# A change to a kernel

A Trainium2 kernel in Tile. Each change is traced through the code before it is run; then its result is given, and at the end why.

## The inputs

From the reference program:

~~~python
D_MODEL = 1024
BATCH = 1
SEQ = 2048
DEPTH = 1
CTX_LEN = 256
GRID_W = 64
N_HEADS = 8
HEAD_DIM = 64
D_ATT = N_HEADS * HEAD_DIM
WIN_ROWS_MAX = 8
WIN_COLS = 16
D_CONV = 512
CONV_WIDTH = 31
N_GROUPS = 4
EXPERTS_PER_GROUP = 8
N_EXPERTS = N_GROUPS * EXPERTS_PER_GROUP
TOP_K_IN_GROUP = 2
D_EXPERT = 512
MOE_BLOCK = 128
NORM_EPS = 1e-6
NEG_INF = -1e30
Q0 = 0
K0 = Q0 + D_ATT
V0 = K0 + D_ATT
GLU0 = V0 + D_ATT
GA0 = GLU0 + 2 * D_CONV
GB0 = GA0 + D_MODEL
D_IN = GB0 + D_MODEL
kernel_name = "hybrid_natten_conformer_hmoe_dit"
_drawn_inputs = setup_inputs
def setup_inputs(seed: int = 0) -> dict:
    key = jax.random.key(seed)
    ks = jax.random.split(key, 25)
    L, D = DEPTH, D_MODEL
    def nrm(k, shape, s):
        return jax.random.normal(k, shape, jnp.float32) * s
    return {
        "x": nrm(ks[0], (BATCH, SEQ, D), 1.0),
        "c": nrm(ks[1], (BATCH, D), 1.0),
        "ctx": nrm(ks[2], (BATCH, CTX_LEN, D), 1.0),
        "c_ctx": nrm(ks[3], (D,), 1.0),
        "w_mod": nrm(ks[4], (L, D, 6 * D), 0.5 * D ** -0.5),
        "b_mod": nrm(ks[5], (L, 6 * D), 0.01),
        "norm_mix": 1.0 + nrm(ks[6], (L, D), 0.02),
        "w_in": nrm(ks[7], (L, D, D_IN), D ** -0.5),
        "rpb": nrm(ks[8], (L, N_HEADS, 2 * WIN_ROWS_MAX - 1, 2 * WIN_COLS - 1), 0.1),
        "w_att_out": nrm(ks[9], (L, D_ATT, D), D_ATT ** -0.5),
        "conv_w": nrm(ks[10], (L, CONV_WIDTH, D_CONV), CONV_WIDTH ** -0.5),
        "conv_b": nrm(ks[11], (L, D_CONV), 0.01),
        "conv_ln_g": 1.0 + nrm(ks[12], (L, D_CONV), 0.02),
        "conv_ln_b": nrm(ks[13], (L, D_CONV), 0.01),
        "w_conv_out": nrm(ks[14], (L, D_CONV, D), D_CONV ** -0.5),
        "w_o": nrm(ks[15], (L, D, D), D ** -0.5),
        "norm_ffn": 1.0 + nrm(ks[16], (L, D), 0.02),
        "w_router_group": nrm(ks[17], (L, D, N_GROUPS), D ** -0.5),
        "b_router_group": nrm(ks[18], (L, N_GROUPS), 0.01),
        "w_router_expert": nrm(ks[19], (L, D, N_EXPERTS), D ** -0.5),
        "b_router_expert": nrm(ks[20], (L, N_EXPERTS), 0.01),
        "w_exp_gate": nrm(ks[21], (L, N_EXPERTS, D, D_EXPERT), D ** -0.5),
        "w_exp_up": nrm(ks[22], (L, N_EXPERTS, D, D_EXPERT), D ** -0.5),
        "w_exp_down": nrm(ks[23], (L, N_EXPERTS, D_EXPERT, D), D_EXPERT ** -0.5),
        "final_norm": 1.0 + nrm(ks[24], (D,), 0.02),
    }
def setup_inputs(seed=0):
    import zlib
    import numpy as np
    out = dict(_drawn_inputs(seed))
    spreads = {}
    factors = {'ctx': 3.399,
     'b_mod': 5.087,
     'norm_mix': 8.0,
     'rpb': 8.0,
     'conv_b': 8.0,
     'conv_ln_g': 8.0,
     'conv_ln_b': 8.0,
     'norm_ffn': 4.938,
     'b_router_group': 8.0,
     'b_router_expert': 8.0,
     'final_norm': 2.852}
    for name, (base, spread) in spreads.items():
        noise = np.random.default_rng([zlib.crc32(name.encode()), seed]).standard_normal(out[name].shape)
        drawn = base * np.exp(spread * noise) if base else spread * noise
        out[name] = __import__('jax').numpy.asarray(drawn.astype(out[name].dtype))
    for name, factor in factors.items():
        out[name] = (out[name] * factor).astype(out[name].dtype)
    return out
~~~

## The kernel

This version passes the check below. Parts that the changes do not touch are left out, as marked.

~~~python
from contextlib import ExitStack
import concourse.bass as bass
import concourse.tile as tile
from concourse import mybir
F32 = mybir.dt.float32
F32R = mybir.dt.float32r
BF16 = mybir.dt.bfloat16
I32 = mybir.dt.int32
AF = mybir.ActivationFunctionType
OP = mybir.AluOpType
AX = mybir.AxisListType
PSUM = bass.MemoryType.PSUM
DRAM = bass.MemoryType.DRAM
S, D, CTX = 2048, 1024, 256
H, HD = 8, 64
NE, DE = 32, 512
NCH, CW = 4, 512
CT, NT = 256, 2
# ... lines 19 to 25 stand in the diff
WR = (0, 4, 12, 20)
WC = (0, 8, 24, 32)
SKL = 23 * 64 + 8 * 64
TAPS = 31
PAD = 128
EPS = 1e-6
BIG = 1e30
def _f(ap):
    return ap.bitcast(F32)
class Net:
    def __init__(self, ctx, tc, I, out, scratch):
        self.ctx, self.tc, self.nc = ctx, tc, tc.nc
        self.I, self.out, self.scratch = I, out, scratch
        nc = tc.nc
        self.V, self.A, self.P, self.T, self.SY = nc.vector, nc.scalar, nc.gpsimd, nc.tensor, nc.sync
# ... lines 41 to 53 stand in the diff
        V.tensor_scalar(out=r, in0=r, scalar1=-0.5, scalar2=1.5, op0=OP.mult, op1=OP.add)
        V.tensor_tensor(out=y, in0=y, in1=r, op=OP.mult)
        return y
    def rstd_v(self, tiles, ss, scale):
        V = self.V
        a, t, y = tiles
        V.tensor_scalar(out=a, in0=ss, scalar1=scale, scalar2=EPS, op0=OP.mult, op1=OP.add)
        V.tensor_scalar(out=t.bitcast(I32), in0=a.bitcast(I32), scalar1=1, scalar2=None, op0=OP.arith_shift_right)
        V.tensor_scalar(out=y.bitcast(I32), in0=t.bitcast(I32), scalar1=-1, scalar2=0x5F3759DF, op0=OP.mult, op1=OP.add)
        V.tensor_scalar(out=a, in0=a, scalar1=-0.5, scalar2=None, op0=OP.mult)
        for _ in range(3):
            V.tensor_tensor(out=t, in0=y, in1=y, op=OP.mult)
            V.tensor_tensor(out=t, in0=t, in1=a, op=OP.mult)
            V.scalar_tensor_tensor(out=y, in0=t, scalar=1.5, in1=y, op0=OP.add, op1=OP.mult)
        return y
    def constants(self):
        ctx, tc, V, P, SY, I = self.ctx, self.tc, self.V, self.P, self.SY, self.I
        cp = self.cp = ctx.enter_context(tc.tile_pool(name="const", bufs=1))
        diff = cp.tile([128, 128], F32, name="diff")
        P.iota(diff, pattern=[[1, 128]], base=0, channel_multiplier=-1, allow_small_or_imprecise_dtypes=True)
        self.ident = cp.tile([128, 128], F32, name="ident")
        V.tensor_scalar(out=self.ident, in0=diff, scalar1=0.0, scalar2=None, op0=OP.is_equal)
        self.tri = cp.tile([128, 128], BF16, name="tri")
        V.tensor_scalar(out=self.tri, in0=diff, scalar1=0.0, scalar2=None, op0=OP.is_gt)
        self.ones = cp.tile([128, 128], BF16, name="ones")
        V.memset(self.ones, 1.0)
        self.mod = cp.tile([128, 48], F32, name="mod")
        self.modc = cp.tile([128, 16], F32, name="modc")
        self.small = {}
        for n, w in (("norm_mix", 8), ("norm_ffn", 8), ("conv_b", 4), ("conv_ln_g", 4), ("conv_ln_b", 4),
                     ("b_mod", 48)):
            t = cp.tile([128, w], F32, name=n)
            self.nc.scalar.dma_start(out=t, in_=I[n])
            self.small[n] = t
        t = cp.tile([128, 4, TAPS], F32, name="conv_w")
        self.nc.scalar.dma_start(out=t, in_=I["conv_w"])
        self.small["conv_w"] = t
    def mod_first(self, pool, pp, tp, between):
        V, A, P, T, SY, I = self.V, self.A, self.P, self.T, self.SY, self.I
        sl = pool.tile([128, 8, 2], F32, name="sl")
        SY.dma_start(out=sl, in_=I["cc_t"])
        A.activation(out=sl, in_=sl, func=AF.Silu)
# ... lines 96 to 99 left out
        for half in range(2):
# ... lines 101 to 113 left out
            A.activation(out=m[:, 2 * half, :], in_=q[0], func=AF.Copy)
# ... lines 115 to 120 left out
    def stage_a(self, wcp):
        ctx, tc, nc = self.ctx, self.tc, self.nc
        V, A, P, T, SY, I = self.V, self.A, self.P, self.T, self.SY, self.I
        sc = self.scratch
        self.q_s = sc("q_s", [2, 4, 128, S], F32)
# ... lines 126 to 128 left out
        self.ga_s = sc("ga_s", [8, 128, S], F32)
        self.gb_s = sc("gb_s", [8, 128, S], F32)
        self.y_s = sc("y_s", [4, 128, S], F32)
# ... lines 132 to 138 left out
        xp = sx.enter_context(tc.tile_pool(name="x", bufs=2, side="right"))
# ... lines 140 to 143 left out
        def load_w(m, stage=None):
# ... lines 145 to 148 left out
            A.activation(out=h, in_=f, func=AF.Copy)
            P.tensor_tensor(out=l, in0=f, in1=_f(h), op=OP.subtract)
            return h, l
        def scale_chunk(xs):
            for t in range(0, len(xs), 2):
                ss = xp.tile([128, 2], F32, name="ss", bufs=4)
                for i in range(2):
                    j = jkp.tile([128, D], F32, name="junk")
                    A.activation(out=j, in_=xs[t + i], func=AF.Square, accum_out=ss[:, i:i + 1])
                r = self.rstd(xp, ss, 2, 1.0 / D)
                for i in range(2):
                    V.tensor_scalar(out=xs[t + i], in0=xs[t + i], scalar1=r[:, i:i + 1], scalar2=None, op0=OP.mult)
        wp = st.enter_context(tc.tile_pool(name="w", bufs=2))
        with tc.tile_pool(name="mod", bufs=1) as mp:
# ... lines 163 to 175 left out
        def ab(key, m):
            bm = small["b_mod"]
            a = self.cp.tile([128, 8], F32, name="a1" + key)
            b = self.cp.tile([128, 8], F32, name="b1" + key)
# ... lines 180 to 183 left out
        def load_chunk(c, q=P):
            src, nt = (I["x"], 4) if c < NCH else (I["ctx"], 2)
            base = c * 4 if c < NCH else 0
            xs = [xp.tile([128, D], F32, name="xt", bufs=XB) for _ in range(nt)]
            for t, x in enumerate(xs):
                q.dma_start(out=x, in_=src[(base + t) * 128:(base + t + 1) * 128, :])
            return xs
        def norm_chunk(c, loaded):
            xs, nt = loaded, len(loaded)
            a1, b1 = AB["x" if c < NCH else "c"]
            w = nt * 128
            def step(k):
                p = tpp.tile([128, CW], F32, name="tp")
                for t in range(nt):
                    T.transpose(p[:, t * 128:(t + 1) * 128], xs[t][:, k * 128:(k + 1) * 128], ident)
                f = xp.tile([128, CW], F32, name="hf")
                A.activation(out=f[:, :w], in_=p[:, :w], func=AF.Identity, scale=a1[:, k:k + 1], bias=b1[:, k:k + 1])
# ... lines 201 to 213 left out
        def do_qk(dst, i, w, c, scale, aside=()):
# ... lines 215 to 217 left out
            if scale == 1.0:
                self.split(h[:, :n], l[:, :n], p)
            else:
                A.activation(out=h[:, :n], in_=p, func=AF.Copy, scale=scale)
                V.scalar_tensor_tensor(out=l[:, :n], in0=p, scalar=scale, in1=_f(h[:, :n]), op0=OP.mult, op1=OP.subtract)
# ... lines 223 to 225 left out
                rows = lambda x: _f(x).rearrange("p (r j c) -> p r j c", r=8, j=4)
                A.activation(out=blocks(hb), in_=rows(h), func=AF.Copy)
                P.tensor_copy(out=blocks(lb), in_=rows(l))
                h, l = hb, lb
            f = (lambda t: t) if scale != 1.0 else _f
            SY.dma_start(out=dst[0, i, :, c * CW:c * CW + n], in_=f(h[:, :n]))
            SY.dma_start(out=dst[1, i, :, c * CW:c * CW + n], in_=f(l[:, :n]))
        def do_v(i, w, c):
            p, n = project(w, c)
            nt = n // 128
            f = xp.tile([128, CW], F32, name="hf")
            A.activation(out=f[:, :n], in_=p, func=AF.Copy)
            q = tpp.tile([128, CW], F32, name="tp")
            for t in range(nt):
                T.transpose(q[:, t * 128:(t + 1) * 128], f[:, t * 128:(t + 1) * 128], ident)
            o = xp.tile([128, 4, 2, 128], F32R, name="vs")
            q4 = q.rearrange("p (t h d) -> p t h d", t=4, h=2)[:, :nt]
            self.split(o[:, :nt, :, 0:64], o[:, :nt, :, 64:128], q4)
            for hh in range(2):
                SY.dma_start(out=self.v_s[2 * i + hh, c * CW:c * CW + n, :].rearrange("(t p) d -> p t d", p=128),
                             in_=_f(o[:, :nt, hh, :]))
# ... lines 247 to 251 left out
        def conv_block(i, u):
            acc = up.tile([128, S], F32, name="cacc")
            cw = small["conv_w"]
            def tap(t):
                if t == 0:
                    V.tensor_scalar(out=acc, in0=u[:, 0:S], scalar1=cw[:, i, 0:1], scalar2=small["conv_b"][:, i:i + 1],
                                    op0=OP.mult, op1=OP.add)
                else:
                    V.scalar_tensor_tensor(out=acc, in0=u[:, t:t + S], scalar=cw[:, i, t:t + 1], in1=acc,
# ... lines 261 to 297 left out
        xp = s3.enter_context(tc.tile_pool(name="v", bufs=2, side="right"))
# ... lines 299 to 310 left out
        for i in range(4):
            u = up.tile([128, S + 30], F32, name="u")
            V.memset(u[:, 0:15], 0.0)
            V.memset(u[:, S + 15:S + 30], 0.0)
# ... lines 315 to 323 left out
        def windows(h, j):
            t = self.v_s[h, 0:S].rearrange("(m r c) d -> r c m d", m=8, r=4, c=64)
# ... lines 326 to 353 left out
    def conv_norm(self, p, tp):
        V, A, T, SY = self.V, self.A, self.T, self.SY
        ident, small = self.ident, self.small
        z_s = self.z_s = self.scratch("z_s", [4, 128, S], F32)
        steps = []
        def chunk(c):
# ... lines 360 to 374 left out
            def norm():
                mv = X["mv"]
                r = self.rstd(p, mv[:, :, 1], 4, 1.0)
# ... lines 378 to 381 left out
            def swish(i):
# ... lines 383 to 386 left out
                A.activation(out=z, in_=q, func=AF.Silu, scale=small["conv_ln_g"][:, i:i + 1],
                             bias=small["conv_ln_b"][:, i:i + 1])
                SY.dma_start(out=z_s[i, :, cs], in_=z)
            steps.append(load)
            steps.extend([lambda t=t: stats(t) for t in range(4)])
            steps.append(norm)
            steps.extend([lambda i=i: swish(i) for i in range(4)])
        for c in range(NCH):
            chunk(c)
        return steps
    def conv_weights(self, p):
        A, P, SY, I = self.A, self.P, self.SY, self.I
        self.w_conv = []
        raw = self.conv_raw = lambda: p.tile([128, 4, CT], F32, name="raw", bufs=2)
        for k in range(4):
# ... lines 402 to 406 left out
            A.activation(out=h, in_=f, func=AF.Copy)
# ... lines 408 to 411 left out
    def conv_parts(self, p, f):
        zh = p.tile([128, 4, CT], F32R, name="zh")
        zl = p.tile([128, 4, CT], F32R, name="zl")
        self.A.activation(out=zh, in_=f, func=AF.Copy)
        self.P.tensor_tensor(out=zl, in0=f, in1=_f(zh), op=OP.subtract)
# ... lines 417 to 421 left out
    def stage_conv(self, between):
        tc = self.tc
        V, A, P, T, SY = self.V, self.A, self.P, self.T, self.SY
        self.ycg_s = self.scratch("ycg_s", [8, 128, S], F32)
        NC = S // CT
# ... lines 427 to 459 left out
    def bias_source(self, p):
        V, SY, I = self.V, self.SY, self.I
# ... lines 462 to 467 left out
        V.tensor_scalar(out=t[:, 16:47], in0=r, scalar1=-1.0, scalar2=None, op0=OP.mult)
# ... lines 469 to 481 left out
    def attention_start(self, hp, kp):
        V, P, SY = self.V, self.P, self.SY
        pi = kp.tile([128, 1], I32, name="pi")
        P.iota(pi, pattern=[[0, 1]], base=0, channel_multiplier=1)
        ri = kp.tile([128, 1], I32, name="ri")
        V.tensor_scalar(out=ri, in0=pi, scalar1=4, scalar2=None, op0=OP.arith_shift_right)
        rq = kp.tile([128, 1], F32, name="rq")
        V.tensor_copy(out=rq, in_=ri)
        cq = kp.tile([128, 1], F32, name="cq")
        V.tensor_copy(out=cq, in_=pi)
        V.scalar_tensor_tensor(out=cq, in0=rq, scalar=-16.0, in1=cq, op0=OP.mult, op1=OP.add)
        it = kp.tile([128, 32], F32, name="it")
        P.iota(it, pattern=[[1, 32]], base=0, channel_multiplier=0, allow_small_or_imprecise_dtypes=True)
# ... lines 495 to 519 left out
        rows = (12, 16, 12)
        tables = [[kp.tile([128, 8 + n, 32], F32, name=f"W{x}{k}") for k, n in enumerate(rows)] for x in range(2)]
# ... lines 522 to 530 left out
        def bias(h, c):
# ... lines 532 to 534 left out
            for k, r0 in enumerate((4, 0, 0)):
                n = rows[k]
                P.tensor_tensor(out=t[k][:, 8:8 + n, :], in0=w[:, r0:r0 + n, :],
                                in1=rm[k][:, :, None].to_broadcast([128, n, 32]), op=OP.add)
            HS[h, "W", c] = t
        def queries(h):
            b, r = h // 2, (h % 2) * 64
            q = HS[h, "q"] = hp.tile([128, S], F32R, name="q")
            for a in range(2):
                P.dma_start(out=q[a * 64:(a + 1) * 64], in_=self.q_s[0, b, r:r + 64, :])
        def queries_low(h):
            b, r = h // 2, (h % 2) * 64
            q = QL[h] = hp.tile([128, S], F32R, name="ql")
# ... lines 548 to 557 left out
        def values_ctx(h):
            v = HS[h, "vc"] = hp.tile([128, 2, 128], F32R, name="vc")
            P.dma_start(out=v, in_=self.v_s[h, S:SK, :].rearrange("(t p) d -> p t d", p=128))
        self.at = HS, QL, Ps, PTs, (load_bias, bias, queries, queries_low, keys, values, values_ctx), it
# ... lines 562 to 568 left out
    def stage_attention(self, ap):
        tc = self.tc
        V, A, P, T, SY, I = self.V, self.A, self.P, self.T, self.SY, self.I
        ident = self.ident
        HS, QL, Ps, PTs, (load_bias, bias, queries, queries_low, keys, values, values_ctx), it = self.at
        att = self.att = ap.tile([128, 4, S], F32, name="att")
        grid = lambda t: t.rearrange("p (r c) -> p r c", c=64)
        with ExitStack() as st:
            wp = st.enter_context(tc.tile_pool(name="aw", bufs=2))
            sp = st.enter_context(tc.tile_pool(name="as", bufs=2, space=PSUM))
            tp = st.enter_context(tc.tile_pool(name="at", bufs=3, space=PSUM))
            both = st.enter_context(tc.tile_pool(name="ao", bufs=1, space=PSUM)).tile([128, 2, 256], F32, name="o")
# ... lines 581 to 584 left out
            def qk(n):
# ... lines 586 to 593 left out
                win = lambda t: grid(t[:, 0:S])[:, WR[i]:WR[i] + nr, WC[j]:WC[j] + 32]
                for o, kk in ((s[:, 0, 256:512], k[:, S:SK]), (s[:, 1, 0:nr * 32], win(k))):
                    T.matmul(o, at(q), kk, start=True, stop=False)
                    T.matmul(o, at(ql), kk, start=False, stop=True)
                mc = wp.tile([128, 1], F32, name="mc", bufs=4)
                sb = wp.tile([128, 768], F32, name="sb", bufs=2)
                t = HS[h, "W", kind[j]][kind[i]]
                V.tensor_tensor_reduce(out=sb[:, 0:w], in0=s.rearrange("p a b -> p (a b)")[:, 256:256 + w],
                                       in1=t.rearrange("p a b -> p (a b)"), scale=1.0, scalar=BIG, op0=OP.add, op1=OP.min,
                                       accum_out=mc)
                return w, sb, mc
            def probs(n, x):
                w, sb, mc = x
                p = Ps[n % 3].rearrange("p a b -> p (a b)")
                A.activation(out=p[:, 0:w], in_=sb[:, 0:w], func=AF.Exp, scale=-1.0, bias=mc,
# ... lines 609 to 611 left out
            def trans(n):
# ... lines 613 to 616 left out
                for blocks, x0 in GROUPS[i]:
                    m = len(blocks)
                    t = tp.tile([128, 4, 128], F32, name="t")
                    for x, b in enumerate(blocks):
                        T.transpose(t[:, x, :], p[:, b, :], ident)
                    self.split(th[:, x0:x0 + m, cols], tl[:, x0:x0 + m, cols], t[:, :m, :])
            def pv(g):
# ... lines 624 to 626 left out
                tiles = [vc[:, 0], vc[:, 1]] + [v[:, 3 * y + m] for m in range(5)]
                o = both[:, y]
                def part(a, b):
                    for x in range(a, b):
                        last = x == 6
                        if not last:
                            T.matmul(o, tiles[x], th[:, x, :], start=(x == 0), stop=False)
                        T.matmul(o[0:64], tiles[x][:, 0:64], tl[:, x, :], start=False, stop=False)
                        if last:
                            T.matmul(o, tiles[x], th[:, x, :], start=False, stop=True)
                def out():
                    r = (h % 2) * 64
                    w = wp.tile([64, 2, 256], F32, name="ot")
                    for x in range(2):
                        A.activation(out=w[:, x], in_=o[64 * x:64 * x + 64], func=AF.Copy)
# ... lines 642 to 644 left out
                return [lambda: part(0, 3), lambda: part(3, 7), out]
            def normalise(b, j):
                rd = wp.tile([128, 4, 2], F32, name="rd")
                rx = wp.tile([128, 4, 2, 64], F32, name="rx")
                def spread():
                    for x in range(2):
                        V.reciprocal(out=rd[:, :, x], in_=den[2 * b + x][:, 4 * j:4 * j + 4])
                    A.activation(out=rx, in_=rd[:, :, :, None].to_broadcast([128, 4, 2, 64]), func=AF.Copy)
                def scale():
                    t = tp.tile([128, 4, 128], F32, name="t")
                    for x in range(4):
                        T.transpose(t[:, x, :], rx[:, x].rearrange("p a b -> p (a b)"), ident)
                    z = grid(att[:, b, :])[:, :, 16 * j:16 * j + 16]
                    V.tensor_tensor(out=z, in0=z, in1=t.rearrange("p a (r c) -> p (a r) c", c=16), op=OP.mult)
                return [spread, lambda: None, lambda: None, scale]
# ... lines 660 to 689 left out
            steps = []
# ... lines 691 to 693 left out
            for n in range(-2, N + 2):
# ... lines 695 to 704 left out
                elif n >= 3:
# ... lines 706 to 709 left out
                    if g % 2:
                        if h % 2:
                            steps += normalise(h // 2, j)
                        if g // 2 + 2 < 4 * H:
                            values((g // 2 + 2) // 4, (g // 2 + 2) % 4)
                if steps:
                    steps.pop(0)()
                if n in (26, 56, 86, 116):
                    load_out(len(self.w_att))
            for f in steps:
                f()
    def mod_rest(self, p, jkp):
        V, A, SY, I = self.V, self.A, self.SY, self.I
        mod, small = self.mod, self.small
        self.rows = self.scratch("rows", [4, D], F32)
        scb = p.tile([128, D], F32, name="scb2", bufs=1)
        SY.dma_start(out=scb, in_=I["cc"][0:1, :].to_broadcast([128, D]))
        A.activation(out=scb, in_=scb, func=AF.Silu)
# ... lines 728 to 733 left out
        def finish():
            V.tensor_tensor(out=mod[:, 16:48], in0=mod[:, 16:48], in1=small["b_mod"][:, 16:48], op=OP.add)
            v4 = p.tile([128, 4, 8], F32, name="v4", bufs=1)
            V.tensor_copy(out=v4[:, 0], in_=mod[:, 16:24])
            V.scalar_tensor_tensor(out=v4[:, 1], in0=mod[:, 32:40], scalar=1.0, in1=small["norm_ffn"], op0=OP.add,
                                   op1=OP.mult)
            V.tensor_copy(out=v4[:, 2], in_=mod[:, 24:32])
            V.tensor_copy(out=v4[:, 3], in_=mod[:, 40:48])
            SY.dma_start(out=self.rows.rearrange("r (k p) -> p r k", p=128), in_=v4)
        return [lambda j=j: dot(j) for j in range(16, 48)] + [finish]
    def stage_out(self, merging):
        ctx, tc, nc = self.ctx, self.tc, self.nc
        V, A, P, T, SY, I = self.V, self.A, self.P, self.T, self.SY, self.I
        sc, ident, att = self.scratch, self.ident, self.att
        self.acc_s = sc("acc_s", [S + 128, D], F32)
        self.h2_s = sc("h2_s", [S + 128, D], F32)
        self.tab_s = sc("tab_s", [S * NE, 2], F32)
        cp = self.cp
        base = self.base = cp.tile([128, NE], F32, name="base")
        V.memset(base, 0.0)
        with ExitStack() as st:
            wp = st.enter_context(tc.tile_pool(name="ow", bufs=1))
            p = st.enter_context(tc.tile_pool(name="ot", bufs=2))
            rp = st.enter_context(tc.tile_pool(name="rt", bufs=2))
# ... lines 758 to 762 left out
            def load_o(k):
                h = wp.tile([128, D], F32R, name=f"woh{k}")
                l = wp.tile([128, D], F32R, name=f"wol{k}")
                f = rows[k // 2] if k in (1, 3) else p.tile([128, D], F32, name="xo", bufs=2)
                SY.dma_start(out=f, in_=I["w_o"][:, k, :])
                (V if k in G1_V else P).tensor_tensor(out=f, in0=f, in1=g1r, op=OP.mult)
                A.activation(out=h, in_=f, func=AF.Copy)
# ... lines 770 to 784 left out
            def tables():
                it = wp.tile([128, NE, 2], F32, name="it")
                V.memset(it, 0.0)
                P.iota(it[:, :, 0], pattern=[[0, NE]], base=S, channel_multiplier=1, allow_small_or_imprecise_dtypes=True)
                SY.dma_start(out=self.tab_s.rearrange("(b p e) c -> p b (e c)", p=128, e=NE),
                             in_=it.rearrange("p e c -> p (e c)")[:, None, :].to_broadcast([128, S // 128, 2 * NE]))
                z = p.tile([128, D], F32, name="xn", bufs=2)
                V.memset(z, 0.0)
                SY.dma_start(out=self.acc_s[S:, :], in_=z)
                SY.dma_start(out=self.h2_s[S:, :], in_=z)
# ... lines 795 to 811 left out
            def products(m, ahl, ks, q=None):
                ah, al = ahl
                if q is None:
# ... lines 815 to 830 left out
            def out_half(t, half, mhl, x):
                mh, ml = mhl
                ts, hs = slice(t * 128, (t + 1) * 128), slice(half * CW, (half + 1) * CW)
                q = pp.tile([128, CW], F32, name="pp")
                for k in range(8):
                    T.matmul(q, mh[:, k, ts], wo[k][0][:, hs], start=(k == 0), stop=False)
                    T.matmul(q, mh[:, k, ts], wo[k][1][:, hs], start=False, stop=False)
                    T.matmul(q, ml[:, k, ts], wo[k][0][:, hs], start=False, stop=(k == 7))
                V.tensor_tensor(out=x[:, hs], in0=q, in1=x[:, hs], op=OP.add)
            def tokens_out(c, t, x):
                r0 = (c * NT + t) * 128
                SY.dma_start(out=self.acc_s[r0:r0 + 128, :], in_=x)
                ss = rp.tile([128, 1], F32, name="ss")
                h = p.tile([128, D], F32, name="xn", bufs=2)
                A.activation(out=h, in_=x, func=AF.Square, accum_out=ss)
                r = self.rstd(rp, ss, 1, 1.0 / D)
# ... lines 847 to 851 left out
                SY.dma_start(out=self.h2_s[r0:r0 + 128, :], in_=h)
# ... lines 853 to 903 left out
            def gate(c, gl, gm, v1, v2):
# ... lines 905 to 918 left out
                src = self.cp.tile([128, NT, 2, 2], F32, name="src", bufs=4)
# ... lines 920 to 923 left out
            def assign(c, m, a1, a2, parts):
# ... lines 925 to 938 left out
                for k, (o, i) in enumerate((a1, a2)):
# ... lines 940 to 944 left out
                ix = self.cp.tile([128, NT, 2], I32, name="ix", bufs=4)
# ... lines 946 to 955 left out
            def first_rows(m, pb):
                at = rp.tile([128, NT], F32, name="at")
                V.scalar_tensor_tensor(out=at, in0=pb[:, :, 0], scalar=1.0, in1=m[:, :, 0], op0=OP.add, op1=OP.mult)
                t1 = rp.tile([128, NT], F32, name="t1")
                V.tensor_scalar(out=t1, in0=tok[:, S // 128 - NT:], scalar1=1.0, scalar2=None, op0=OP.add)
# ... lines 961 to 974 left out
            NC = S // CT
# ... lines 976 to 979 left out
            a2r, b2r = rows = [wp.tile([128, D], F32, name=f"row{r}") for r in range(2)]
            row = lambda r, t: SY.dma_start(out=t, in_=self.rows[r:r + 1, :].to_broadcast([128, D]))
# ... lines 982 to 986 left out
            for c in range(NC + 1):
                prev, now = c > 0, c < NC
                lg = lp.tile([128, CT], F32, name="lg") if prev else None
                if now:
# ... lines 991 to 1004 left out
                    xs = [tokens_in(c, t) for t in range(NT)]
# ... lines 1006 to 1027 left out
                if now:
                    out_half(0, 0, mhl, xs[0])
                    if todo:
                        assign(*todo.pop(0))
                if prev:
                    logit(3, lg, HL.pop(3))
                    f = p.tile([72, CT], F32, name="lgf", bufs=1)
                    A.activation(out=f, in_=lg[:72], func=AF.Copy)
                if now:
                    out_half(0, 1, mhl, xs[0])
                    hn.append(tokens_out(c, 0, xs[0]))
                if prev:
                    todo.append((c - 1, *choose(logits(f))))
                if now:
                    out_half(1, 0, mhl, xs[1])
                    out_half(1, 1, mhl, xs[1])
                    hn.append(tokens_out(c, 1, xs[1]))
# ... lines 1045 to 1048 left out
    def fetch(self, d, e, n):
        f = self.wr_pool.tile([128, D], F32, name="ws", bufs=WS)
        self.SY.dma_start(out=f, in_=self.I["w_gu" if d is self.WG else "w_d"][e, n])
        self.raw[d is self.WG, e, n] = f
    def load(self, d, e, n):
        A, V, P = self.A, self.V, self.P
        gu = d is self.WG
# ... lines 1056 to 1058 left out
        pool, tag, bufs = (self.wr_pool, "a", GB) if gu and n < 3 else (self.wl_pool, "b", GB) if gu else (self.wl_pool, "d", DB)
        h = pool.tile([128, D], F32R, name="wh" + tag, bufs=bufs)
        l = pool.tile([128, D], F32R, name="wl" + tag, bufs=bufs)
        A.activation(out=h, in_=f, func=AF.Copy)
# ... lines 1063 to 1074 left out
    def stage_moe(self):
        ctx, tc, nc = self.ctx, self.tc, self.nc
        V, A, P, T, SY, I = self.V, self.A, self.P, self.T, self.SY, self.I
        ident = self.ident
        IO = bass.IndirectOffsetOnAxis
        with ExitStack() as st:
            cp = st.enter_context(tc.tile_pool(name="mc", bufs=1))
# ... lines 1082 to 1087 left out
            cnt = cp.tile([1, NE], I32, name="cnt")
            V.tensor_copy(out=cnt, in_=self.base[0:1, :])
            V.tensor_scalar(out=cnt, in0=cnt, scalar1=63, scalar2=None, op0=OP.add)
            V.tensor_scalar(out=cnt, in0=cnt, scalar1=6, scalar2=None, op0=OP.arith_shift_right)
            g2r = cp.tile([128, D], F32, name="g2r")
            SY.dma_start(out=g2r, in_=self.rows[3:4, :].to_broadcast([128, D]))
            slot = cp.tile([128, NE, 2], F32, name="slot")
            SY.dma_start(out=slot, in_=self.tab_s[0:128 * NE, :].rearrange("(p e) c -> p e c", p=128))
            slo = cp.tile([128, NE, 2], F32, name="slo")
            SY.dma_start(out=slo, in_=self.tab_s[128 * NE:256 * NE, :].rearrange("(p e) c -> p e c", p=128))
            ids = cp.tile([128, NE], I32, name="ids")
            V.tensor_copy(out=ids, in_=slot[:, :, 0])
            ido = cp.tile([128, NE], I32, name="ido")
            V.tensor_copy(out=ido, in_=slo[:, :, 0])
            _, nblk = nc.values_load_multi_w_load_instructions(
                cnt, min_val=0, max_val=S // 64,
                skip_runtime_bounds_check_because="an expert has at most one slot per token")
            pah = cp.tile([128, 4, 128], F32R, name="pah")
            pal = cp.tile([128, 4, 128], F32R, name="pal")
            ps = cp.tile([128, DE], F32, name="ps")
            xo = cp.tile([128, 8, 128], F32R, name="xo")
            xol = cp.tile([128, 8, 128], F32R, name="xol")
            yo = cp.tile([128, D], F32, name="yo")
            P.memset(yo, 0.0)
            yt = cp.tile([128, D], F32, name="yt")
            yq = [yp.tile([128, CW], F32, name=f"y{half}") for half in range(2)]
            yw = cp.tile([64, D], F32, name="yw")
            WG, WD, load = self.WG, self.WD, self.load
            def gather(x, idx, src=self.h2_s):
                P.indirect_dma_start(out=x, out_offset=None, in_=src[:, :], in_offset=IO(ap=idx, axis=0))
                return x
            def rows_t(x, to=None):
                xh, xl = to or [p.tile([128, 8, 128], F32R, name=n, bufs=1) for n in ("xh", "xl")]
                def step(b):
                    t = tp.tile([128, 4, 128], F32, name="t")
                    for k in range(4):
                        T.transpose(t[:, k, :], x[:, (b * 4 + k) * 128:(b * 4 + k + 1) * 128], ident)
                    self.split(xh[:, b * 4:b * 4 + 4, :], xl[:, b * 4:b * 4 + 4, :], t)
                return (xh, xl), [lambda: step(0), lambda: step(1)]
            def add_rows(y, n, idx):
                P.indirect_dma_start(out=self.acc_s[:, :], out_offset=IO(ap=idx, axis=0), in_=y[:n], in_offset=None,
# ... lines 1129 to 1140 stand in the diff
                xh, xl = x
                at = lambda n: [f() for f in mid.get(n, ())]
                def turn(half):
                    t = tp.tile([128, 4, 128], F32, name="t")
                    for k in range(2):
                        T.transpose(t[:, k, :], ps[:, half * 256 + k * 128:half * 256 + (k + 1) * 128], ident)
                    ks = slice(2 * half, 2 * half + 2)
                    self.split(pah[:, ks, :], pal[:, ks, :], t[:, 0:2, :])
                for half in range(2):
                    q = gp.tile([128, 2, 256], F32, name="g")
                    for n in range(4):
                        h, l = WG[e][4 * half + n]
                        for j in range(2):
                            k, c = 2 * n + j, slice(j * CW, (j + 1) * CW)
                            T.matmul(q, xh[:, k, :], h[:, c], start=(k == 0), stop=False)
                            T.matmul(q, xh[:, k, :], l[:, c], start=False, stop=False)
                            T.matmul(q, xl[:, k, :], h[:, c], start=False, stop=(k == 7))
                        at(4 * half + n)
                        if half and n == 2:
                            turn(0)
                    a = ps[:, half * 256:half * 256 + 256]
                    A.activation(out=a, in_=q[:, 0, :], func=AF.Silu)
                    V.scalar_tensor_tensor(out=a, in0=a, scalar=w, in1=q[:, 1, :], op0=OP.mult, op1=OP.mult)
                for f in between:
                    f()
                y, qs = yt, yq
                for k in range(4):
                    h, l = WD[e][k]
                    for half, q in enumerate(qs):
                        c = slice(half * CW, (half + 1) * CW)
                        T.matmul(q, pah[:, k, :], h[:, c], start=(k == 0), stop=False)
                        T.matmul(q, pah[:, k, :], l[:, c], start=False, stop=False)
                        T.matmul(q, pal[:, k, :], h[:, c], start=False, stop=(k == 3))
                    if k == 0:
                        turn(1)
                    at(8 + k)
                def results():
                    V.tensor_tensor(out=y[:, 0:CW], in0=qs[0], in1=g2r[:, 0:CW], op=OP.mult)
                    A.activation(out=y[:, CW:D], in_=qs[1], func=AF.Copy)
                    P.tensor_tensor(out=y[:, CW:D], in0=y[:, CW:D], in1=g2r[:, CW:D], op=OP.mult)
                    if z is None:
# ... lines 1182 to 1192 left out
            def block64(e, idx, w, z=None, y=None, aside=()):
# ... lines 1194 to 1200 left out
                def turn(ks):
                    t = tp.tile([128, 4, 128], F32, name="t")
                    for i, k in enumerate(ks):
# ... lines 1204 to 1206 left out
                for half, a, b in ((0, 0, 256), (1, 0, 128), (1, 128, 256)):
                    w2 = b - a
                    q = gp.tile([128, 2, 256], F32, name="g")[:, :, 0:w2]
                    for n in range(4):
                        h, l = WG[e][4 * half + n]
                        for j in range(2):
                            k = 2 * n + j
                            hw, lw = (z.rearrange("p (j x c) -> p j x c", j=2, x=2)[:, j, :, a:b] for z in (h, l))
                            pair(q, xo[:, k, :], hw, lw, k == 0, k == 7)
                        if a and n == 1:
                            turn((0, 1))
                        if aside and (w2 == 256 or n % 2):
                            aside.pop(0)()
                    s = p.tile([64, 2, 256], F32, name="s", bufs=2)[:, :, 0:w2]
                    A.activation(out=s, in_=q[64:128], func=AF.Copy)
                    V.tensor_tensor(out=s, in0=q[0:64], in1=s, op=OP.add)
                    A.activation(out=s[:, 0, :], in_=s[:, 0, :], func=AF.Silu)
                    V.scalar_tensor_tensor(out=ps[0:64, half * 256 + a:half * 256 + b], in0=s[:, 0, :], scalar=w,
                                           in1=s[:, 1, :], op0=OP.mult, op1=OP.mult)
                if z is None:
                    y = yt
                qs = yq
                def down(k, halves=(0, 1)):
                    h, l = WD[e][k]
                    for half in halves:
                        c = slice(half * CW, (half + 1) * CW)
                        pair(qs[half], pah[:, k, :], h[:, c], l[:, c], k == 0, k == 3)
                free = lambda: aside and aside.pop(0)()
                down(0)
                turn((2,))
                free()
                down(1)
                free()
                down(2, (0,))
                turn((3,))
                free()
                down(2, (1,))
                down(3)
                for half, q in enumerate(qs):
# ... lines 1246 to 1256 stand in the diff
                        cnt[0:1, e:e + 8], engines=(mybir.EngineType.Pool,), min_val=0, max_val=S // 64,
                        skip_runtime_bounds_check_because="an expert has at most one slot per token")[1]
                with tc.If(self.beyond[e % 8] > 2):
                    with tc.If(self.beyond[e % 8] <= 3) as few:
                        gather(yo[0:64], ido[0:64, e:e + 1])
                    with few.Else():
                        gather(yo, ido[:, e:e + 1])
            def second(e):
                x, steps = rows_t(yo, (xo, xol))
                for f in steps:
                    f()
                block(e, x, ido[:, e:e + 1], slo[:, e, 1:2])()
            st.enter_context(tc.manual_schedule())
            order = [(WG, n) for n in range(8)] + [(WD, n) for n in range(4)]
            ahead = [(WG, 0), (WG, 1)]
            ld = lambda e, d, n: (lambda: load(d, e, n))
            new = lambda e: gather(p.tile([128, D], F32, name="xg", bufs=2), ids[:, e:e + 1])
            xg = {0: self.x0, 1: new(1)}
            x, steps = rows_t(xg.pop(0))
            steps[0]()
            steps[1]()
            for e in range(NE):
                more = e + 1 < NE
                rest(e)
                if e + 2 < NE:
                    xg[e + 2] = new(e + 2)
                late = [ld(e, d, n) for d, n in order if n not in d.get(e, ())]
                mid = {n: [] for n in range(12)}
                late[0]()
                late[1]()
                for n, f in zip((0, 1, 2, 3, 4, 5, 6, 8), late[2:]):
                    mid[n].append(f)
                if more:
                    for n, (d, m) in enumerate(ahead):
                        mid[8].append(ld(e + 1, d, m))
                mid[10].append(lambda: rows_t64(yo))
                nx, steps = rows_t(xg.pop(e + 1)) if more else (None, ())
                if not more:
                    break
                tc.mark_branch_hint_location(f"more{e}", hint=nblk[e] > 2, engines=[mybir.EngineType.PE])
                results = block(e, x, ids[:, e:e + 1], slot[:, e, 1:2], mid, steps)
                x = nx
                with tc.If(nblk[e] > 2, label=f"more{e}", preferred_fallthrough_block=True) as more_rows:
                    results()
                    with tc.If(nblk[e] <= 3) as few:
                        block64(e, ido[0:64, e:e + 1], slo[0:64, e, 1:2])
                    with few.Else():
                        with tc.If(nblk[e] <= 4) as few:
                            second(e)
                        with few.Else():
                            second(e)
                            with tc.For_i(4, nblk[e], 1) as b:
                                sl = p.tile([64, 2], F32, name="sl", bufs=1)
                                SY.dma_start(out=sl, in_=self.tab_s.rearrange("(p e) c -> p e c", e=NE)[bass.ds(b * 64, 64), e, :])
                                si = p.tile([64, 1], I32, name="si", bufs=1)
                                V.tensor_copy(out=si, in_=sl[:, 0:1])
                                gather(yo[0:64], si[:, 0:1])
                                rows_t64(yo)
                                block64(e, si[:, 0:1], sl[:, 1:2])
                with more_rows.Else():
                    results()
            e = NE - 1
            fn = p.tile([128, D], F32, name="xg", bufs=2)
            SY.dma_start(out=fn, in_=I["final_norm"].to_broadcast([128, D]))
            z = gather(p.tile([128, D], F32, name="xg", bufs=2), ids[:, e:e + 1], self.acc_s)
            nt = S // 128
            xs, rows = [], lambda t: slice(t * 128, (t + 1) * 128)
            def read(x):
                SY.dma_start(out=x, in_=self.acc_s[rows(len(xs)), :])
                xs.append(x)
            def reads():
                for _ in range(9):
                    read(sp.tile([128, D], F32, name="ws", bufs=WS))
                for t in ("wha", "wla") * 2:
                    read(_f(sp.tile([128, D], F32R, name=t, bufs=GB)))
                for t in ("xh", "xl"):
                    read(_f(p.tile([128, 8, 128], F32R, name=t, bufs=1)).rearrange("p k c -> p (k c)"))
            mid[8].append(reads)
            mid[10].append(lambda: gather(yo[0:64], ido[0:64, e:e + 1], self.acc_s))
            block(e, x, ids[:, e:e + 1], slot[:, e, 1:2], mid, z=z)()
# ... lines 1337 to 1364 stand in the diff
                for f in aside:
                    f()
# ... lines 1367 to 1385 stand in the diff
                scale(z, self.rstd(p, s1, 1, 1.0 / D, 64), 64)
            put = put_rows(y, 128, ids[:, e:e + 1])
            with tc.If(nblk[e] > 2):
                put64 = put_rows(yo[0:64], 64, ido[0:64, e:e + 1])
                tc.declare_no_dep(put64.ins, put.ins, reason="an expert's slots hold different rows")
                with tc.If(nblk[e] > 3):
                    with tc.For_i(3, nblk[e], 1) as b:
                        sl = p.tile([64, 2], F32, name="sl", bufs=1)
                        SY.dma_start(out=sl, in_=self.tab_s.rearrange("(p e) c -> p e c", e=NE)[bass.ds(b * 64, 64), e, :])
                        si = p.tile([64, 1], I32, name="si", bufs=1)
                        V.tensor_copy(out=si, in_=sl[:, 0:1])
                        gather(yo[0:64], si[:, 0:1])
                        rows_t64(yo)
                        gather(yo[0:64], si[:, 0:1], self.acc_s)
                        block64(e, si[:, 0:1], sl[:, 1:2], yo[0:64], y)
                        finish64(yo[0:64])
                        put_rows(yo[0:64], 64, si[:, 0:1])
_INS = ["x", "ctx", "cc", "cc_t", "w_mod_n", "w_mod_t", "b_mod", "norm_mix", "w_in", "rpb", "w_att", "conv_w", "conv_b", "conv_ln_g",
        "conv_ln_b", "w_conv", "w_o", "norm_ffn", "w_r", "b_r", "w_gu", "w_d", "final_norm"]
def _layout(np, i):
    a = {k: np.asarray(v) for k, v in i.items()}
    o = {}
    col = lambda v, n: np.ascontiguousarray(v.reshape(n, 128).T)
    o["x"] = a["x"].reshape(S, D)
    o["ctx"] = a["ctx"].reshape(CTX, D)
    o["cc"] = np.stack([a["c"].reshape(D), a["c_ctx"].reshape(D)])
    o["cc_t"] = np.ascontiguousarray(o["cc"].reshape(2, 8, 128).transpose(2, 1, 0))
    o["w_mod_n"] = np.ascontiguousarray(a["w_mod"][0][:, :2 * D]).reshape(8, 128, 2 * D)
    o["w_mod_t"] = np.ascontiguousarray(a["w_mod"][0].T).reshape(48, 128, D)
    o["b_mod"] = col(a["b_mod"][0], 48)
    o["norm_mix"] = col(a["norm_mix"][0], 8)
    o["norm_ffn"] = col(a["norm_ffn"][0], 8)
    o["w_in"] = np.ascontiguousarray(a["w_in"][0].reshape(8, 128, 36, 128).transpose(2, 1, 0, 3))
    o["rpb"] = a["rpb"][0].reshape(120, 31)
    kp = lambda w, k: np.ascontiguousarray(w.reshape(k, 128, -1).transpose(1, 0, 2))
    o["w_att"] = kp(a["w_att_out"][0], 4)
    o["w_conv"] = kp(a["w_conv_out"][0], 4)
    o["w_o"] = kp(a["w_o"][0], 8)
    o["conv_w"] = np.ascontiguousarray(a["conv_w"][0].reshape(TAPS, 4, 128).transpose(2, 1, 0))
    for n in ("conv_b", "conv_ln_g", "conv_ln_b"):
# ... lines 1426 to 1433 left out
def build(tc, I, out, scratch=None, stop=None):
    with ExitStack() as ctx:
        if scratch is None:
# ... lines 1437 to 1453 left out
        if stop == "att":
            d = scratch("att_s", [128, 4, S], F32)
# ... lines 1456 to 1463 left out
def kernel(**inputs):
# ... lines 1465 to 1469 left out
    arrays, I = {}, {}
    for n in _INS:
        v = np.ascontiguousarray(laid[n])
        arrays[f"in_{n}_dram"] = v
        I[n] = nc.dram_tensor(f"in_{n}_dram", v.shape, mybir.dt.from_np(v.dtype), kind="ExternalInput").ap()
    out = nc.dram_tensor("out_0_dram", (S + PAD, D), F32, kind="ExternalOutput").ap()
# ... lines 1476 to 1478 left out
    return r.results[0]["out_0_dram"][:S].reshape(1, S, D)
~~~

## The check

Each version is built for the chip and then run in the instruction-level simulator with its race detector on. The run must end, and the outputs must be finite and agree with the reference within bounds. A version can fail by a data race, a semaphore race, a deadlock, NaN or inf, wrong values, a read of memory that it has not written, or a refusal by the build. The simulator fills memory that was never written with NaN and refuses most reads of bytes that still belong to an earlier tile. Tile gives a tile its slot at its first write; tiles of one tag take their slots in the order in which the code first writes them, while other ready work may be reordered; a deadlock over slots is found when the kernel is built.

## Change 1, to the kernel above

~~~diff
--- before.py
+++ after.py
@@ -19,7 +19,6 @@
 GB, DB, WS = 5, 4, 9
 XB = 8
 G1_V = (1, 3, 5, 7)
-OTHER = (2, 5, 12)
 FIRST_X = (6, 8, 10, 12)
 POOL_LO = (("g", 1), ("d", 2))
 SK = S + CTX
@@ -41,13 +40,13 @@
     def split(self, hi, lo, src):
         self.A.activation(out=hi, in_=src, func=AF.Copy)
         self.V.tensor_tensor(out=lo, in0=src, in1=_f(hi), op=OP.subtract)
-    def rstd(self, pool, ss, n, scale, rows=128):
+    def rstd(self, pool, ss, n, scale, rows=128, tag=""):
         V = self.V
-        a = pool.tile([128, n], F32, name="rs_a")[:rows]
+        a = pool.tile([128, n], F32, name="rs_a" + tag)[:rows]
         V.tensor_scalar(out=a, in0=ss, scalar1=scale, scalar2=EPS, op0=OP.mult, op1=OP.add)
-        r = pool.tile([128, n], F32, name="rs_r")[:rows]
+        r = pool.tile([128, n], F32, name="rs_r" + tag)[:rows]
         self.A.activation(out=r, in_=a, func=AF.Sqrt)
-        y = pool.tile([128, n], F32, name="rs_y")[:rows]
+        y = pool.tile([128, n], F32, name="rs_y" + tag)[:rows]
         V.reciprocal(out=y, in_=r)
         V.tensor_tensor(out=r, in0=y, in1=y, op=OP.mult)
         V.tensor_tensor(out=r, in0=r, in1=a, op=OP.mult)
@@ -1129,12 +1128,8 @@
                                      compute_op=OP.add)
             def square(ss, i, y, n=128):
                 A.activation(out=junk[:n], in_=y, func=AF.Square, accum_out=ss[:n, i:i + 1])
-            def scale(y, r, n=128, other=False):
-                if other:
-                    A.activation(out=y, in_=y, func=AF.Copy, scale=r)
-                    P.tensor_tensor(out=y, in0=y, in1=fn[:n], op=OP.mult)
-                else:
-                    V.scalar_tensor_tensor(out=y, in0=y, scalar=r, in1=fn[:n], op0=OP.mult, op1=OP.mult)
+            def scale(y, r, n=128):
+                V.scalar_tensor_tensor(out=y, in0=y, scalar=r, in1=fn[:n], op0=OP.mult, op1=OP.mult)
             def put_rows(y, n, idx):
                 return P.indirect_dma_start(out=self.out[:, :], out_offset=IO(ap=idx, axis=0), in_=y, in_offset=None)
             def block(e, x, idx, w, mid={}, between=(), z=None):
@@ -1246,11 +1241,11 @@
                     c = slice(half * CW, (half + 1) * CW)
                     A.activation(out=y[0:64, c], in_=q[64:128], func=AF.Copy)
                     V.tensor_tensor(out=y[0:64, c], in0=q[0:64], in1=y[0:64, c], op=OP.add)
-                P.tensor_tensor(out=y[0:64], in0=y[0:64], in1=g2r[0:64], op=OP.mult)
+                (P if z is None else V).tensor_tensor(out=y[0:64], in0=y[0:64], in1=g2r[0:64], op=OP.mult)
                 if z is None:
                     add_rows(y, 64, idx)
                 else:
-                    P.tensor_tensor(out=z, in0=y[0:64], in1=z, op=OP.add)
+                    V.tensor_tensor(out=z, in0=y[0:64], in1=z, op=OP.add)
             def rest(e):
                 if e % 8 == 0:
                     self.beyond = nc.values_load_multi_w_load_instructions(
@@ -1337,28 +1332,31 @@
             y = yt
             read(p.tile([128, D], F32, name="xg", bufs=2))
             junk = cp.tile([128, D], BF16, name="junk")
-            tiles = ([*range(4), nt], [*range(4, 10)], [*range(10, 13)], [*range(13, nt), nt + 1])
+            tiles = ([*range(4)], [*range(4, 9)], [*range(9, 14)], [14, 15, nt, nt + 1])
             xs += [y, yo[0:64]]
             ss = [cp.tile([128, len(ts)], F32, name=f"fs{i}") for i, ts in enumerate(tiles)]
             V.memset(ss[3], 1.0)
             part = lambda t: [t in ts for ts in tiles].index(True)
-            rs = [[cp.tile([128, len(ts)], F32, name=f"r{n}{i}") for n in "ary"] for i, ts in enumerate(tiles)]
+            r0 = [cp.tile([128, len(tiles[0])], F32, name=f"r{n}") for n in "ary"]
             r = {}
-            def sums(i, t):
+            def sums(t):
+                i = part(t)
                 square(ss[i], tiles[i].index(t), xs[t], 64 if t > nt else 128)
-            def finish(i, t):
-                n = 64 if t > nt else 128
-                scale(xs[t], r[i][:n, tiles[i].index(t):tiles[i].index(t) + 1], n, other=t in OTHER)
+            def finish(t):
+                n, i = 64 if t > nt else 128, part(t)
+                scale(xs[t], r[i][:n, tiles[i].index(t):tiles[i].index(t) + 1], n)
                 if t < nt:
                     SY.dma_start(out=self.out[rows(t), :], in_=xs[t])
-            root = lambda i: r.update({i: self.rstd_v(rs[i], ss[i], 1.0 / D)})
+            def root(i):
+                if i == 0:
+                    r[i] = self.rstd_v(r0, ss[i], 1.0 / D)
+                else:
+                    r[i] = self.rstd(cp, ss[i], len(tiles[i]), 1.0 / D, tag=str(i))
             def finishing():
-                S = lambda *ts: [lambda t=t: sums(part(t), t) for t in ts]
-                F = lambda *ts: [lambda t=t: finish(part(t), t) for t in ts]
-                R = lambda i: [lambda: root(i)]
-                steps = [S(0), S(1), S(2), S(3, nt) + R(0), S(4) + F(0), S(5) + F(1), S(6) + F(2), S(7, 8) + F(3),
-                         S(9) + R(1), S(10) + F(4, 5), S(11) + F(6, 7)]
-                return [lambda fs=fs: [f() for f in fs] for fs in steps]
+                S, F = (lambda t: lambda: sums(t)), (lambda t: lambda: finish(t))
+                both = lambda f, g: lambda: (f(), g())
+                return [S(0), S(1), S(2), lambda: None, S(3), lambda: root(0), F(0), S(4), both(S(5), F(1)),
+                        both(S(6), F(2)), both(S(7), F(3))]
             with tc.If(nblk[e] > 2) as more_rows:
                 aside = finishing()
                 block64(e, ido[0:64, e:e + 1], slo[0:64, e, 1:2], yo[0:64], yw, aside)
@@ -1367,19 +1365,18 @@
             with more_rows.Else():
                 for f in finishing():
                     f()
-            end = lambda t: finish(part(t), t)
-            sums(2, 12)
-            end(8)
-            end(9)
+            sums(8)
+            root(1)
+            for t in range(9, 14):
+                sums(t)
+                finish(t - 5)
             root(2)
-            for t in (13, 14, 15, nt + 1):
-                sums(3, t)
-            end(10)
-            end(11)
-            end(12)
+            for t, f in zip((nt + 1, nt, 14, 15), range(9, 13)):
+                sums(t)
+                finish(f)
             root(3)
-            for t in (13, 14, 15, nt, nt + 1):
-                end(t)
+            for t in (nt + 1, nt, 13, 14, 15):
+                finish(t)
             s1 = cp.tile([64, 1], F32, name="fs1")
             def finish64(z):
                 square(s1, 0, z, 64)
~~~

### Trace

1. Hunks, in the diff's order.
 - (a) `OTHER` is removed.
 - (b) `rstd` takes `tag`, which is appended to the names `rs_a`, `rs_r`, `rs_y`.
 - (c) `scale` loses its ScalarE plus GpSimd path.
 - (d) The tail of `block64` puts its multiply and add on VectorE when `z` is given; SBUF `y`, `g2r`, `z`.
 - (e) `tiles` is regrouped, `rs` becomes one triple `r0`, and `root` uses `rstd(cp, ..., tag=str(i))` for groups 1 to 3. `finishing` is rebuilt with 11 steps.
 - (f) The order of `sums`, `root` and `finish` after the If is new.

2. Names. Does anything still use `OTHER` or the `other` keyword? The printed uses were the old `finish` and the old `scale`, and both are rewritten. The remaining callers of `scale` are `scale(xs[t], r[i][...], n)` and `scale(z, self.rstd(p, s1, 1, 1.0 / D, 64), 64)`, both with three positional arguments, which fit `scale(y, r, n=128)`. Left-out lines cannot be searched. Older `rstd` calls get `tag=""` and so the old names. In the last call 64 is still the fifth positional argument, `rows`.

3. Indices of `xs`. `reads` gives 9 `ws` tiles, 4 from `("wha", "wla") * 2`, and 2 from `xh`, `xl`: indices 0 to 14. `read(p.tile(... name="xg" ...))` is 15. `xs += [y, yo[0:64]]` gives 16 = `y` and 17 = `yo[0:64]`. With `nt` = 16, the groups are 0-3, 4-8, 9-13 and {14, 15, 16, 17}: each index is in exactly one group, so `part` finds all of them. Widths are 4, 5, 5, 4, matching the `ss` tiles.

4. Does every column of `ss` get its write before its root, on both sides of the If?
 - Group 0: steps 1, 2, 3 and 5 sum tiles 0, 1, 2 and 3; step 6 is `root(0)`. Complete.
 - Group 1: steps 8 to 11 sum 4, 5, 6, 7; then after the If `sums(8)` and `root(1)`. Complete, columns 0 to 4.
 - Group 2: `for t in range(9, 14)` sums 9 to 13, then `root(2)`. Complete.
 - Group 3: the `zip` yields (17, 9), (16, 10), (14, 11), (15, 12), so columns 3, 2, 0, 1 are written before `root(3)`. Column 3 is written only on 64 rows by `square(..., 64)`; rows 64 to 127 keep 1.0 from `V.memset(ss[3], 1.0)`. So `root(3)` reads no unwritten bytes and stays finite.

5. Does every tile get finished once, after its root?
 - In either branch: step 7 is `F(0)`, and steps 9, 10 and 11 carry `F(1)`, `F(2)`, `F(3)`, all after `root(0)`.
 - First loop: t = 9 finishes 4, t = 11 finishes 6, t = 13 finishes 8, all with `r[1]` set.
 - Zip loop: 9, 10, 11, 12 with `r[2]` set.
 - Last loop: 17, 16, 13, 14, 15; tile 13 uses `r[2]` column 4, the others `r[3]`.
 That is 0 to 17 without gaps or repeats. A tile is squared before it is scaled in place: for example `sums(12)` comes with `finish(7)`, and `finish(12)` comes three passes after the loop ends.

6. How many steps does `block64` pop? Half 0 has `w2 == 256`: four pops. Each of the two 128-wide passes pops at n = 1 and n = 3: four more. `free()` runs three times. Total 11, equal to the new list's length. `for f in aside: f()` would run any left over. Both branches trace their own `finishing()`. `root(0)` writes `r0`, allocated outside, so `r[0]` names the same tile in either branch and is used only there. The only group statistic that crosses the If is `ss[1]`, whose four columns are written in both arms.

7. Are tiles 16 and 17 complete when summed? They now come after the If. `yo[0:64]` is filled by the gather in `mid[10]`, and when `nblk[e] > 2` also by `V.tensor_tensor(out=z, in0=y[0:64], in1=z, op=OP.add)` with `z = yo[0:64]`. Both precede `sums(nt + 1)`. With `nblk[e] <= 2` its contents are gathered rows; its `put64` is inside the If and so skipped. `y` is finished by the `block(..., z=z)()` call before the If, while `block64` there uses `yw`, so delaying `sums(nt)` leaves the data untouched. The combining lines of `results` for `z` are left out.

8. New VectorE operands in `block64`. `y[0:64]`, `g2r[0:64]` and `z` are all fp32 SBUF starting at partition 0, output included. The Trainium skill's Vector engine page warns of a hang when an instruction's two SBUF inputs start in different quadrants; here both are quadrant 0. In the For loop `y` is `yt` and `z` is `yo[0:64]`: same starts. The neighbours on VectorE are the add from PSUM, `V.tensor_tensor(out=y[0:64, c], in0=q[0:64], ...)`, with one PSUM input, and its write of `y` is read by the multiply. That same-engine dependency needs a semaphore by the same page, and Tile tracks it as a read after write. `scale` reads `xs[t]`, `fn[:n]` and `r[i][:n, ...]`, all also from partition 0.

9. The new `rstd` in `cp`. Could tags or slots collide, with `bufs=1`? Tags are `rs_a1`, `rs_r1`, `rs_y1`, up to `rs_y3`, each requested once. Thus no `r[1]` is displaced by `root(2)`, which matters because `finish(13)` reads `r[2]` after `root(3)`. Without distinct tags that would have waited on a live slot; `name="rs_y" + tag` closes it. The `s1` call uses pool `p` with empty tag. Tile count: 12 small tiles before, 3 + 9 = 12 now, with 18 fp32 columns per triple member against 19, so space does not grow.

10. Cross-engine order of `root(1)`: VectorE scales, ScalarE takes Sqrt, VectorE does the reciprocal and the correction. ScalarE's Sqrt follows `sums(8)` in its queue, and VectorE's first line needs only `sums(8)`. The next ScalarE work, `sums(9)`, reads an already loaded tile and `junk`. No circular wait arises even with `manual_schedule` keeping code order. The arguments of Sqrt are sums of squares over D plus EPS, hence positive. The same `rstd` formula serves other norms, and its Newton step tightens the loose table the ScalarE page describes.

11. The `xg` slots: `fn`, `z` and the last read share two. `fn` remains live until the last `scale`, now read by VectorE only; `z`'s last printed use is in `block`, before the read. The change adds no `xg` tile. Removing the GpSimd multiply leaves its row DMAs, `SY.dma_start(out=self.out[rows(t), :], ...)`, dependent on the VectorE write. `put` still follows all of them in the code, so the overlapping rows of `out` are seen by Tile in the same order.

12. Weighing. No fault was found in coverage, naming, operands or engine order. The riskiest new access is the read of `r[2]` column 4 by `finish(13)` after `root(3)`; `tag=str(i)` closes it with a tile of its own. Next is `ss[1]` carried across the branches, written in both arms and completed by `sums(8)`. The remaining risk lies in left-out lines. The forecast is a pass.

Verdict before the run: it passes the check (chance of passing: 90 in 100).

### Result

The version passed the check. It also gave the right result on a Trainium2 chip.

## Why change 1 passed

A near version deadlocked:

~~~text
DeadlockException: Deadlock detected!
Tile rs_y_37433 (needed by I-37434, InstReciprocal from kernel.py::50) is waiting for a slot of tag 'rs_y' (without tag= or offset=, a tile's tag is its name) of pool 'mc' (bufs=1); all of that tag's slots are held by rs_y_37411.
If the tiles on a line above must be live at the same time, raise bufs= for their tag or give some of them another tag.
  line 1473, in kernel: with tile.TileContext(nc) as tc:
~~~

From that version to this one:

~~~diff
--- before.py
+++ after.py
@@ -41,11 +41,11 @@
         self.A.activation(out=hi, in_=src, func=AF.Copy)
         self.V.tensor_tensor(out=lo, in0=src, in1=_f(hi), op=OP.subtract)
-    def rstd(self, pool, ss, n, scale, rows=128):
+    def rstd(self, pool, ss, n, scale, rows=128, tag=""):
         V = self.V
-        a = pool.tile([128, n], F32, name="rs_a")[:rows]
+        a = pool.tile([128, n], F32, name="rs_a" + tag)[:rows]
         V.tensor_scalar(out=a, in0=ss, scalar1=scale, scalar2=EPS, op0=OP.mult, op1=OP.add)
-        r = pool.tile([128, n], F32, name="rs_r")[:rows]
+        r = pool.tile([128, n], F32, name="rs_r" + tag)[:rows]
         self.A.activation(out=r, in_=a, func=AF.Sqrt)
-        y = pool.tile([128, n], F32, name="rs_y")[:rows]
+        y = pool.tile([128, n], F32, name="rs_y" + tag)[:rows]
         V.reciprocal(out=y, in_=r)
         V.tensor_tensor(out=r, in0=y, in1=y, op=OP.mult)
@@ -1352,5 +1352,5 @@
                     r[i] = self.rstd_v(r0, ss[i], 1.0 / D)
                 else:
-                    r[i] = self.rstd(cp, ss[i], len(tiles[i]), 1.0 / D)
+                    r[i] = self.rstd(cp, ss[i], len(tiles[i]), 1.0 / D, tag=str(i))
             def finishing():
                 S, F = (lambda t: lambda: sums(t)), (lambda t: lambda: finish(t))
~~~

The easiest break was slot lifetime in `cp`, pool 'mc' with `bufs=1`. `root(2)` produces `r[2]`, and `finish(13)` reads its last column in `for t in (nt + 1, nt, 13, 14, 15)`, after `root(3)`. With one shared name, the third result could not take a slot until `finish(13)` released the second. But under `st.enter_context(tc.manual_schedule())`, `finish(13)`, a VectorE instruction, is written after the reciprocal of `root(3)` on that same engine: a cycle.

The near version's message shows this: an `InstReciprocal` needs `rs_y_37433`, and the only slot is held by `rs_y_37411`. The message does not name the groups; likely they are `root(3)` and `root(2)`. `root(1)` fits badly as holder, since its last reader, `finish(8)`, comes before `root(2)`. Tags `rs_a` and `rs_r` do not appear, as those tiles are read only inside `rstd`.

The lines that differ, `name="rs_y" + tag` and `tag=str(i)`, give each group its own slot. The deciding rule, that tiles of one tag share `bufs` slots and a tile's tag is its name, is stated by the message. The earlier kernel was protected because `rs` allocated a separately named triple per group.

The trace in hindsight. The forecast was right, and step 9 decided it: `finish(13)` reads `r[2]` after `root(3)`, and distinct tags keep that slot.

Step 9, false: "18 fp32 columns per triple member against 19". The old groups were 5 + 6 + 3 + 4 = 18; the new are 4 + 5 + 5 + 4 = 18.

Step 5, loosely put: "finish(12) comes three passes after the loop ends". It is in the fourth pass of the zip loop, with three passes before it; the order still holds.

Step 9 also ties `r[1]` to `finish(13)`; `r[1]` is last read by `finish(8)`, before `root(2)`, so only the `r[2]` hold mattered.

Step 10, false: that `sums(9)` "reads an already loaded tile and `junk`". `square` writes `junk`, as `out=junk[:n]`, and reads only the tile; the conclusion that no circular wait arises is not affected.

Step 2 (other uses of `OTHER`) and step 7 (the `z` lines of `results`) rested on left-out lines. The pass settles both for the simulator; the chip run gave the right result too.

To carry over. When a helper that allocates under fixed names is called several times on a `bufs=1` pool under a manual schedule, list the last reader of each returned tile and check whether it is written after the next call's first write of that tag.
